# A change to a kernel

A Trainium2 kernel in raw Bass. Each change is traced through the code before it is run; then its result is given, and at the end why.

## The inputs

From the reference program:

~~~python
D_MODEL = 1024
BATCH = 1
SEQ = 1024
DEPTH = 1
HEAD_DIM = 64
DIL_GROUPS = ((128, 1), (512, 4), (2048, 16))
N_DIL_GROUPS = 3
A_HEADS_PER_GROUP = 4
A_HEADS = N_DIL_GROUPS * A_HEADS_PER_GROUP
A_WIDTH = A_HEADS * HEAD_DIM
A_OUT = A_HEADS_PER_GROUP * HEAD_DIM
SB_HEADS = 8
SB_WIDTH = SB_HEADS * HEAD_DIM
BLOCK = 128
ROPE_THETA = 10000.0
MEM_LEN = 256
X_HEADS = 4
X_HEAD_DIM = 128
X_WIDTH = X_HEADS * X_HEAD_DIM
D_FF = ((8 * D_MODEL // 3 + 127) // 128) * 128
CONV_WIDTH = 3
EPS = 1e-6
IN_COLS = 3 * A_WIDTH + 3 * SB_WIDTH + 2 * D_MODEL
CHUNK = 64
N_META = 16
Q_BLOCK = 128
NEG_INF = -1e30
ROPE_BASE = 10000.0
FOX_HEADS = 8
FOX_HEAD_DIM = D_MODEL // (2 * FOX_HEADS)
FOX_WIDTH = FOX_HEADS * FOX_HEAD_DIM
MLA_HEADS = 8
MLA_NOPE_DIM = 64
MLA_ROPE_DIM = 32
MLA_V_DIM = D_MODEL // (2 * MLA_HEADS)
MLA_Q_RANK = D_MODEL // 4
MLA_KV_RANK = D_MODEL // 8
MLA_QK_DIM = MLA_NOPE_DIM + MLA_ROPE_DIM
MLA_WIDTH = MLA_HEADS * MLA_V_DIM
D_IN = sum(IN_SPLITS)
def setup_inputs(seed=0):
    out = dict(first_inputs(seed))
    for name, value in second_inputs(seed + 1).items():
        if name != "x":
            out[name + "_2"] = value
    return out
def setup_inputs(seed=0):
    import zlib
    import numpy as np
    out = dict(_drawn_inputs(seed))
    spreads = {}
    factors = {'ln_mix_g': 3.94,
     'b_gate': 8.0,
     'ln_x_g': 8.0,
     'ln_mem_g': 8.0,
     'q_norm_2': 6.078,
     'kv_norm_2': 3.896,
     'ln_ffn_g': 5.76,
     'conv_b': 6.079}
    for name, (base, spread) in spreads.items():
        noise = np.random.default_rng([zlib.crc32(name.encode()), seed]).standard_normal(out[name].shape)
        drawn = base * np.exp(spread * noise) if base else spread * noise
        out[name] = __import__('jax').numpy.asarray(drawn.astype(out[name].dtype))
    for name, factor in factors.items():
        out[name] = (out[name] * factor).astype(out[name].dtype)
    return out
~~~

## The kernel

This version passes the check below. Parts that the changes do not touch are left out, as marked.

~~~python
from contextlib import ExitStack
import concourse.bass as bass
from concourse import mybir
F32 = mybir.dt.float32
F32R = mybir.dt.float32r
BF16 = mybir.dt.bfloat16
ACT = mybir.ActivationFunctionType
ALU = mybir.AluOpType
AX_X = mybir.AxisListType.X
P = 128
D = 1024
C = D // P
# ... lines 13 to 61 left out
    def unit(self, i, u):
        return self.u0 + i * self.units + u
# ... lines 64 to 82 left out
def a_order():
    out, unit = [], 0
    banks = [(g, u) for g in range(A_GROUPS) for u in range(4 if g < 2 else 2)]
    for h in range(2):
        for x, (g, u) in enumerate(banks):
# ... lines 88 to 97 left out
    for h in range(2):
        for x, (g, u) in enumerate(banks):
# ... lines 100 to 122 left out
def pair_order(metas=True):
    out, unit = ([("k", 0), ("v", 1), ("vtm", 2)], 3) if metas else ([], 0)
# ... lines 125 to 160 left out
    assert unit == (FOX_UNITS if metas else MLA_UNITS)
    return out
LAG = 3
MLA_UNITS, FOX_UNITS = 56, 59
# ... lines 165 to 168 left out
    out, unit = [], 0
# ... lines 170 to 177 left out
def program(nc, a, out):
# ... lines 179 to 203 left out
    st_fox = Stage(st_log, 1, list("wwwxoo") * 4, 4 * FOX_UNITS, 12)
# ... lines 205 to 215 left out
    with ExitStack() as ctx:
        def sem(name):
            return ctx.enter_context(nc.semaphore(name))
        def sb(name, shape, dt=F32, where=ctx):
            return where.enter_context(nc.sbuf_tensor(name, shape, dt))
# ... lines 221 to 231 left out
        identb = masks[:, 0, :]
        m_band = masks[:, 1:3, :].rearrange("p a b -> p (a b)")
        m_bandT = masks[:, 3:5, :].rearrange("p a b -> p (a b)")
        m_own, m_ownT = masks[:, 2, :], masks[:, 3, :]
        m_pair, m_pairT = masks[:, 5, :], masks[:, 6, :]
        m_sb = masks[:, 7, :]
# ... lines 238 to 248 left out
        shift_at = -(-nc.sbuf_base // 32) * 32
# ... lines 250 to 311 left out
                cv = [sb(f"conv_val{n}", [P, T], F32, s2) for n in range(2)]
                aH = sb("act_high", [P, 2, T], F32R, s2)
                aL = sb("act_low", [P, 2, T], F32R, s2)
        first.close()
        with ExitStack() as s:
            oT = sb("oT", [P, 8, T], F32, s)
            with ExitStack() as s2:
                lz, lx, lcs, one_row = (sb(n, [8, T + META], F32, s2) for n in ("lz", "lx", "lcs", "one_row"))
                cH = sb("decay_high", [8, T + META], F32R, s2)
                cL = sb("decay_low", [8, T + META], F32R, s2)
                kept = [sb(f"kept{n}", [P, D], F32, s2) for n in range(4)]
                g_fin = sb("fin_gain_rows", [P, D], F32, s2)
            with ExitStack() as s2:
                yF = sb("yF", [P, C, T], F32, s2)
                g_post = sb("post_gain_rows", [P, D], F32, s2)
            m3 = [sb(f"max_parts{h}", [P, NT, 3], F32, s) for h in range(2)]
            mN = [sb(f"minus_max{h}", [P, NT], F32, s) for h in range(2)]
            mtH = [sb(f"maxT_high{h}", [NT, P], F32R, s) for h in range(2)]
            mtL = [sb(f"maxT_low{h}", [NT, P], F32R, s) for h in range(2)]
            v_meta = sb("meta_values", [META, P], F32, s)
            vt_at = -(-nc.sbuf_base // 32) * 32
            uF = sb("uF", [P, T], F32, s)
            sb("values_meta_columns", [P, META], F32, s)
            dF = sb("dF", [P, T], F32, s)
            with ExitStack() as s2:
                p32 = sb("probs", [P, 2, HALF], F32, s2)
                VH = sb("v_high", [P, NT + 1, MW], F32R, s2)
                VL = sb("v_low", [P, NT + 1, MW], F32R, s2)
# ... lines 340 to 345 stand in the diff
                    cqH = sb("latent_q_high", [P, 2, T], F32R, s3)
                    sb("up_to_the_keys_end", [P, 2 * META], F32, s3)
# ... lines 348 to 353 stand in the diff
            t_ = nc.alloc_sbuf_tensor_at(name, shape, F32R, offset=over[0])
            over[0] += shape[1] * 4
            assert over[0] <= h_at + C * T * 4
            return t_
        PH = [over_h(f"probs_high{n}", [P, HALF]) for n in range(4)]
        PL = [over_h(f"probs_low{n}", [P, HALF]) for n in range(4)]
        q_at = over[0]
        QS = [over_h(f"query_high{h}", [P, T]) for h in range(2)]
        QX = [over_h(f"query_rows{h}", [P, T]) for h in range(2)]
        over[0] = q_at
        lat = nc.alloc_sbuf_tensor_at("latents", [P, 3, T + META], F32, offset=h_at)
        cqL = over_h("latent_q_low", [P, 2 * T])[:, :].rearrange("p (c t) -> p c t", c=2)
        rot_parts, rot_q = (nc.alloc_sbuf_tensor_at(n, [P, T], F32, offset=over[0] + k * T * 4)
                            for k, n in enumerate(("rotation_parts", "rotated_queries")))
        chunk = lambda t_, c, n: t_[:, c:c + 1, 0:n].rearrange("p a b -> p (a b)")
        QH, QL = ([[chunk(t_, 4 * s_ + h, T) for h in range(2)] for s_ in range(2)] for t_ in (NH, NL))
        KH, KL = ([[chunk(t_, 4 * s_ + 2 + h, T + META) for h in range(2)] for s_ in range(2)] for t_ in (NH, NL))
        x_in = [nc.alloc_sbuf_tensor_at(f"x_in{n}", [P, D], F32, offset=nl_at + n * D * 4) for n in range(NT)]
        rows_of = rows_in[0:2] + x_in + rows_in[2:3]
        ps = ctx.enter_context(nc.psum_tensor("ps", [P, 8, HALF], F32))
        pair = [ps[:, 2 * n:2 * n + 2, :].rearrange("p a b -> p (a b)") for n in range(2)]
        bank = [ps[:, 4 + n, :] for n in range(4)]
        turned_v = ps[:, 6:8, :].rearrange("p a b -> p (a b)")
        c_landed = sem("c_landed")
        c_ready = sem("c_ready")
        x_landed = [sem(f"x_landed{n}") for n in range(11)]
        id_landed, vecs_landed, eps_set, n_ss = (
            sem(x) for x in ("identity_landed", "vectors_landed", "eps_set", "n_row_squares_summed"))
# ... lines 382 to 387 left out
        unit_done = sem("unit_done")
# ... lines 389 to 420 left out
            sem(x) for x in ("rope2_landed", "q_nope_ready", "k_nope_ready", "rope_dve_step", "q_rope_ready",
                             "q_rope_high_ready", "m_qk_parts_ready"))
# ... lines 423 to 456 left out
        def wait_unit(eng, st, i, u):
            eng.wait_ge(unit_done, st.unit(i, u) + 1)
# ... lines 459 to 502 left out
        def square_at(name, c):
            sq_, nrm_ = NORMS[name][6:8]
            for n, group in enumerate(SUMMED.get(name, ())):
# ... lines 506 to 636 left out
        def busy(o, n):
            for _ in range(n):
                nc.tensor.matmul(o, identb, masks[:, 0:4, :].rearrange("p a b -> p (a b)"), start=True, stop=True)
# ... lines 640 to 643 left out
        def dense(pe, st, i, k, w, xh, xl, kc=C, width=T, ready=None, at=0, step=P, meta=None, parts=None,
# ... lines 645 to 648 left out
            part = lambda t, c: t[slot][:, at + c * step:at + c * step + P]
            if meta is not None:
                if ready is not None:
# ... lines 652 to 658 left out
            for h0 in range(0, width, HALF):
# ... lines 660 to 662 left out
                for c in range(kc):
                    if (h0, c) in between:
                        between[h0, c]()
                    if ready is not None and h0 == 0:
                        pe.wait_ge(parts or n_lo, ready + c + 1)
# ... lines 668 to 670 left out
        def dense_meta(pe, st, k, w, u):
# ... lines 672 to 674 left out
            for x in (2, 0, 1):
# ... lines 676 to 682 left out
                if x == 2:
                    mm.then_inc(unit_done, 1)
# ... lines 685 to 696 left out
        def dense2(pe, st, i, k, w, ready, parts=None, apart=1):
# ... lines 698 to 702 left out
            for c, x in order:
                pe.wait_ge(parts or n_lo, ready + c + 1)
# ... lines 705 to 711 left out
        def update(pe, st, i, k0, w0, xh, xl, kc, norm=None, last_half=None):
            per = C // kc
            for f in range(C):
                dense(pe, st, i, k0 + f, w0 + f // per, xh, xl, kc=kc, at=(f % per) * P, step=per * P,
# ... lines 716 to 761 left out
        G0, G, G1, F0, FFN, F1, GT0, GT, FOX, LAT, MLA, OUT = (
# ... lines 763 to 787 left out
        def _(sp):
# ... lines 789 to 809 left out
            for p in range(2):
                A = st_a[p]
                for g in range(A_GROUPS):
                    for n, first in enumerate((QA, KA, VA)):
# ... lines 814 to 823 left out
            with sp.Fori(0, SB.iters) as i:
                for q in range(2):
                    for n, first in enumerate((QB, KB, VB)):
# ... lines 827 to 867 left out
            sp.dma_start(g_fin[:, :], a["ln_f_g"].rearrange("(o d) -> o d", o=1).broadcast_to([P, D])).then_inc(g_rows, 16)
            for t in range(NT):
                wait_freed(sp, GT0, 0, 2 + t)
                sp.dma_start(scratch_t[t * P:(t + 1) * P, :], kept[t % 4][:, :]).then_inc(k_out[t % 4], 16)
            with sp.Fori(1, GT.iters) as i:
                gt_tiles(GT, i, i + 1)
            load_parts(sp, st_log, 0, 0, C, [(cols(0, 8, C), w_in2[:, :, FLOG:FLOG + 8])])
            def fox_tiles(pb):
                for n, first in enumerate((FQ, FK, FV)):
                    col = first + pb * P
                    load_tile(sp, FOX, 0, 3 * pb + n, (0, P, w_in2[:, :, col:col + P]))
            def maxima_rows(st, pb, rows):
                for h in range(2):
                    unit = [w[-1] for w in PO if w[:2] == ("mt", h)][0]
                    wait_unit_freed(sp, st, 0, FOX_UNITS * pb + unit)
                    for row_, part in ((rows[h][0], mtH), (rows[h][1], mtL)):
                        sp.dma_start(row_.bitcast(F32).rearrange("o (a b) -> o a b", b=P),
                                     part[h][:, :].bitcast(F32)).then_inc(p_rows[h], 16)
            fox_tiles(0)
            sp.wait_ge(k_set, 1)
            sp.wait_ge(l_spill, 32)
            for pb in range(4):
                sp.wait_ge(unit_done, FOX.unit(0, FOX_UNITS * pb))
                for h in range(2):
                    sp.dma_start(KX[h][HD:HD + 2, :].bitcast(F32), scratch_c[:, 2 * pb + h:2 * pb + h + 1, :]
                                 .rearrange("a b c -> a (b c)")).then_inc(kx_in[h], 16)
                if pb < 3:
                    fox_tiles(pb + 1)
                else:
                    for x in range(2):
                        load_tile(sp, LAT, 0, x, (0, P, w_in2[:, :, CQ + x * P:CQ + (x + 1) * P]))
                maxima_rows(FOX, pb, [(QX[h][ROWS:ROWS + 1, :], QX[h][ROWS + 1:ROWS + 2, :]) for h in range(2)])
            sp.dma_start(rope_m[0:64, :], a["rope_m"][0:64, :]).then_inc(rope2_in, 16)
            sp.dma_start(rope_m[64:96, :], a["rope_m"][96:P, :]).then_inc(rope2_in, 16)
            sp.dma_start(rope_m[96:P, :], a["rope_m"][96:P, :]).then_inc(rope2_in, 16)
            load_tile(sp, LAT, 0, 2, (0, P, w_in2[:, :, CKV:CKV + P]))
            load_parts(sp, LAT, 0, 3, C, [
                (cols(0, 32, C), w_in2[:, :, KR:KR + 32]), (cols(HD, 16, C), w_in2[:, :, KR + 16:KR + 32]),
                (cols(HD + 16, 16, C), w_in2[:, :, KR:KR + 16])])
            def mla_tiles(pm):
                uq = lambda h, f, w: w_uq[:, :, (2 * pm + h) * 96 + f:(2 * pm + h) * 96 + f + w]
                ukv = lambda h, f: w_ukv[:, (2 * pm + h) * P + f:(2 * pm + h) * P + f + HD]
                latent = lambda h: (lambda t: t[:, 256 + HD * h:256 + HD * h + HD])
                load_parts(sp, MLA, pm, 0, C + 2 + 10 * pm, [
                    (cols(0, HD, 2), uq(0, 0, HD)), (cols(HD, HD, 2), uq(1, 0, HD)),
                    (latent(0), ukv(0, 0)), (latent(1), ukv(1, 0))])
                load_parts(sp, MLA, pm, 1, C + 2 + 10 * pm + 3, [
                    (cols(0, 32, 2), uq(0, HD, 32)), (cols(32, 32, 2), uq(1, HD, 32)),
                    (cols(64, 16, 2), uq(0, 80, 16)), (cols(80, 16, 2), uq(0, 64, 16)),
                    (cols(96, 16, 2), uq(1, 80, 16)), (cols(112, 16, 2), uq(1, 64, 16)),
                    (latent(0), ukv(0, HD)), (latent(1), ukv(1, HD))])
            mla_tiles(0)
            for pm in range(4):
                if pm < 3:
                    mla_tiles(pm + 1)
                else:
                    for n in range(2):
                        load_tile(sp, OUT, 0, n, (0, D, w_o2[:, n:n + 1, :]))
                for h in range(2):
                    wait_unit_freed(sp, MLA, pm, m_turn[h])
                    for x, part in enumerate((mtH, mtL)):
                        sp.dma_start(QL[pm % 2][h][ROWS + x:ROWS + x + 1, :].bitcast(F32).rearrange("o (a b) -> o a b", b=P),
                                     part[h][:, :].bitcast(F32)).then_inc(p_rows[h], 16)
            for n in range(2, 16):
# ... lines 932 to 941 left out
        def _(pool):
# ... lines 943 to 990 left out
            for s_ in range(2):
                for h in range(2):
                    for n, (to, value) in enumerate(((KH, 1.0), (KL, 0.0), (QH, 0.0), (QL, 0.0))):
# ... lines 994 to 1020 left out
        def _(act):
# ... lines 1022 to 1102 left out
            with act.Fori(0, SB.iters) as i:
                for q in range(2):
# ... lines 1105 to 1118 left out
                    for n in range(24 + 2):
                        if n < 24:
                            c0 = sb_first(n)
                            x = xS[n % 4][:, c0:HALF]
                            act.wait_ge(unit_done, SB.unit(i, U + n) + 1)
# ... lines 1124 to 1279 left out
            def attend_act(st, i, q, pb, scale, k_u):
                U = FOX_UNITS * q
# ... lines 1282 to 1306 left out
            for pb in range(4):
                J, U = 6 * pb, FOX_UNITS * pb
                wait_done(act, FOX, 0, J)
                for h in range(2):
                    for o in (0, HD):
                        nc.scalar.activation(QS[h][o:o + HD, :], pair[FOX.slot(J)][HD * h:HD * h + HD, :],
                                             ACT.Copy, scale=HD ** -0.5).then_inc(f_qh, 1)
                wait_done(act, FOX, 0, J + 1)
                wait_unit(act, FOX, 0, U)
                for h in range(2):
                    for src, part in decay_keys(FOX, J + 1, U, slice(HD * h, HD * h + HD)):
                        nc.scalar.activation(part(KS[h][0:HD, :]), src, ACT.Copy).then_inc(f_kh, 1)
                wait_unit(act, FOX, 0, U + 1)
                act.wait_ge(p_o, pb + 1)
                last, first = third_parts(FOX, J + 2, U + 1, slice(0, P))
                nc.scalar.activation(last[1](vtF[:, :]), last[0], ACT.Copy).then_inc(unit_free[FOX.bank(U + 1)], 1)
                wait_done(act, FOX, 0, J + 2)
                nc.scalar.activation(first[1](vtF[:, :]), first[0], ACT.Copy).then_inc(job_free[FOX.slot(J + 2)], 1)
                values_high(FOX, 0, J + 3, pb)
                attend_act(FOX, 0, pb, pb, 1.0, J + 4)
# ... lines 1327 to 1454 left out
        def _(dve):
# ... lines 1456 to 1489 left out
            def link(ins):
                step[0] += 1
                ins.then_inc(a_dve, 1)
                dve.wait_ge(a_dve, step[0])
            dve.wait_ge(tile_done, KV.w0 + KV.iters * KV.tiles)
            for g in range(A_GROUPS):
                link(nc.vector.memset(vA[g][:, :, HD:P], 1.0))
            dve.wait_ge(spilled, 16)
            for g in range(A_GROUPS):
                for h in range(2):
                    link(nc.vector.memset(qA[g][h][HD * (1 - h):HD * (1 - h) + HD, :], 0.0))
            dve.wait_ge(rope_in, 32)
            def rope(A, p, k, dst, g):
# ... lines 1503 to 1507 left out
                link(nc.vector.tensor_tensor(rot2[:, :], rot2[:, :], sin_a[:, :], ALU.mult))
# ... lines 1509 to 1512 left out
                link(r)
# ... lines 1514 to 1542 left out
            def row(A, p, h):
                dve.wait_ge(a_rows[h], 48 * (p + 1))
                r0, r1, r2 = mrows
                link(nc.vector.tensor_tensor(r0.rearrange("o (a r) -> o r a", r=4), r0.rearrange("o (a r) -> o r a", r=4),
                                             r1.rearrange("o (r a) -> o r a", r=4), ALU.min))
                link(nc.vector.tensor_tensor(r0.rearrange("o (a r) -> o r a", r=16), r0.rearrange("o (a r) -> o r a", r=16),
                                             r2.rearrange("o (r a) -> o r a", r=16), ALU.min))
                link(nc.vector.tensor_copy(shift[h][HD:HD + 1, :], r0))
                nc.vector.tensor_tensor(shift[h][0:1, :], r0, shift[h][HD:HD + 1, :].bitcast(F32), ALU.subtract)\
                    .then_inc(a_row, 1)
            def gather(A, k, h, g):
# ... lines 1554 to 1563 left out
                link(r)
# ... lines 1565 to 1567 left out
            for p in range(2):
# ... lines 1569 to 1577 left out
                seq = a_order()
                for what in seq:
                    if what[0] == "p1":
                        _, h, g, u, unit = what
                        maxima(A, h, g, u, unit)
                    elif what[0] == "vt2":
                        values(A, p, 2)
                    elif what[0] == "mt":
                        turned(A, p, what[1], what[2])
                    elif what[0] == "row":
                        row(A, p, what[1])
                    elif what[0] == "pv" and what[3] == A_LAST[what[2]]:
                        dve.wait_ge(a_pv, 20 * p + what[4] + 1)
                        gather(A, 10 + 3 * what[1] + what[2], what[1], what[2])
                link(nc.vector.reciprocal(acc_d[:, :], acc_d[:, :]))
                dve.wait_ge(spilled, 16)
                link(nc.vector.tensor_tensor(yT[:, p, :], acc_u[:, :], acc_d[:, :], ALU.mult))
                nc.vector.sem_inc(a_y, 1)
            def soft_parts(n0, n):
                c0 = sb_first(n)
                dve.wait_ge(s_sp, n0 + n + 1)
                if n >= 3:
                    dve.wait_ge(s_tri, n0 + (n - 2))
                else:
                    dve.wait_ge(s_tri, n0)
                nc.vector.tensor_copy(spH[n % 3][:, c0:HALF], xS[n % 4][:, c0:HALF]).then_inc(s_hi, 1)
                dve.wait_ge(s_hi, n0 + n + 1)
                nc.vector.tensor_tensor(spL[n % 3][:, c0:HALF], xS[n % 4][:, c0:HALF],
                                        spH[n % 3][:, c0:HALF].bitcast(F32), ALU.subtract).then_inc(s_lo, 1)
# ... lines 1607 to 1612 stand in the diff
                    J, U = 5 * q, 24 * q
                    n0 = i * 48 + U + 4
                    dve.wait_ge(s_qh, i * 8 + (4 * q + 4))
                    for h in range(2):
                        rows = slice(HD * h, HD * h + HD)
                        r = nc.vector.scalar_tensor_tensor(sQL[h][rows, :], pair[SB.slot(J)][rows, :], HD ** -0.5,
                                                           sQ[h][rows, :].bitcast(F32), ALU.mult, ALU.subtract)
                    r.then_inc(job_free[SB.slot(J)], 1)
                    dve.wait_ge(s_kh, i * 6 + (3 * q + 3))
                    for h in range(2):
                        r = nc.vector.tensor_tensor(sK[h][HD:P, :], pair[SB.slot(J + 1)][HD * h:HD * h + HD, :],
                                                    sK[h][0:HD, :].bitcast(F32), ALU.subtract)
                    r.then_inc(job_free[SB.slot(J + 1)], 1)
                    dve.wait_ge(s_tri, n0)
                    dve.wait_ge(s_acc, n0)
                    for chain in range(4):
                        r = nc.vector.memset(accS[chain][:, :], 0.0)
                    r.then_inc(s_zero, 1)
                    dve.wait_ge(s_zero, i * 2 + q + 1)
                    wait_done(dve, SB, i, J + 3)
                    nc.vector.tensor_copy(vS[:, :, :].rearrange("p a b -> p (a b)"), pair[SB.slot(J + 3)])\
                        .then_inc(job_free[SB.slot(J + 3)], 1)
                    for n in range(1, 24 + 1):
                        if n >= 1:
                            m = n - 1
                            c0 = sb_first(m)
                            dve.wait_ge(s_l, n0 + m + 1)
                            x = xS[m % 4][:, c0:HALF]
                            nc.vector.scalar_tensor_tensor(x, bank[SB.bank(U + m)][:, c0:HALF], 0.0, x,
# ... lines 1642 to 1774 left out
                    wait_done(dve, LG, 0, 0)
                r = nc.vector.tensor_scalar(dst, src, vecs[0:8, V_BF:V_BF + 1], -1.0, ALU.add, ALU.mult)
                r.then_inc(unit_free[LG.bank(0)] if src.shape[1] == META else job_free[LG.slot(0)], 1)
            wait_freed(dve, LG, 0, 0)
            nc.vector.sem_inc(l_dve, 1)
            nc.vector.scalar_tensor_tensor(lx[:, :], lz[:, :], -1.0, lz[:, :], ALU.mult, ALU.min).then_inc(l_dve, 1)
            dve.wait_ge(l_act, 2)
            nc.vector.scalar_tensor_tensor(lz[:, :], lz[:, :], 0.0, lx[:, :], ALU.max, ALU.add).then_inc(l_cs, 1)
            dve.wait_ge(l_cs, 1)
            nc.vector.tensor_tensor_scan(lcs[:, :], one_row[:, :], lz[:, :], 0.0, ALU.mult, ALU.add).then_inc(l_cs, 1)
            dve.wait_ge(l_cs, 2)
            nc.vector.tensor_copy(cH[:, :], lcs[:, :]).then_inc(l_hl, 1)
            dve.wait_ge(l_hl, 1)
            nc.vector.tensor_tensor(cL[:, :], lcs[:, :], cH[:, :].bitcast(F32), ALU.subtract).then_inc(l_hl, 1)
            dve.wait_ge(l_spill, 32)
            for n in range(4):
                dve.wait_ge(k_out[n], 32)
            for h in range(2):
                nc.vector.memset(m3[h][:, :, :], NEG)
                nc.vector.memset(KX[h][HD:P, :].bitcast(F32), 1.0)
                nc.vector.memset(QX[h][HD:P, :].bitcast(F32), 0.0)
            def query_low(pb):
                x = pair[FOX.slot(6 * pb)]
                dve.wait_ge(f_qh, pb * 4 + 4)
                for h in range(2):
                    r = nc.vector.scalar_tensor_tensor(QX[h][0:HD, :], x[HD * h:HD * h + HD, :], HD ** -0.5,
                                                       QS[h][0:HD, :].bitcast(F32), ALU.mult, ALU.subtract)
                r.then_inc(job_free[FOX.slot(6 * pb)], 1)
            query_low(0)
# ... lines 1804 to 1809 stand in the diff
                dve.wait_ge(p_vh, pb + 1)
                dst = lambda v_: v_[:, 0:NT, :].rearrange("p t (s d) -> p t s d", s=3)[:, :, 0:3:2, :]
                nc.vector.tensor_tensor(dst(VL), pair[st.slot(k)].rearrange("p (t s d) -> p t s d", s=2, d=HD),
                                        dst(VH).bitcast(F32), ALU.subtract).then_inc(job_free[st.slot(k)], 1)
            def attend_dve(st, i, q, pb, out_chunk):
                U = FOX_UNITS * q
                def denominators(h, k_u):
                    dve.wait_ge(p_pv, pb * 28 + (14 * (h + 1) + 4))
                    dve.wait_ge(p_o, pb + 1)
                    nc.vector.tensor_copy(dF[HD * h:HD * h + HD, :],
                                          pair[st.slot(k_u + h)][HD * (1 - h):HD * (1 - h) + HD, :]).then_inc(p_den, 1)
                k_u = out_chunk[1]
                for what in PO:
                    if what[0] == "vtm":
                        b = st.bank(U + 2)
                        wait_unit(dve, st, i, U + 2)
                        dst = lambda v_: v_[0:META, NT, :].rearrange("p (s d) -> p s d", s=3)[:, 0:3:2, :]
                        src = bank[b][0:META, 0:P].rearrange("p (s d) -> p s d", s=2)
                        nc.vector.tensor_copy(dst(VH), src).then_inc(p_vm, 1)
                        dve.wait_ge(p_vm, pb + 1)
                        nc.vector.tensor_tensor(dst(VL), src, dst(VH).bitcast(F32), ALU.subtract)\
                            .then_inc(unit_free[b], 1)
                    elif what[0] == "lo":
                        n = what[1]
                        half, j = BLOCKS[n % 14]
                        c0 = (j % 4) * P if j >= 0 and j // 4 == half else 0
                        rows = META if j < 0 else P
                        unit = P2_UNIT[n]
                        wait_unit_freed(dve, st, i, U + unit)
# ... lines 1839 to 1844 left out
                    elif what[0] in ("p1", "p1two"):
# ... lines 1846 to 1848 left out
                        if what[0] == "p1two":
                            for t, at, n in TWO:
                                r = nc.vector.tensor_reduce(m3[h][:, t, 0:1], bank[b][:, at:at + n], AX_X, ALU.max)
# ... lines 1852 to 1880 left out
            for pb in range(4):
                J, U = 6 * pb, FOX_UNITS * pb
                if pb:
                    query_low(pb)
                wait_freed(dve, FOX, 0, J)
                for h in range(2):
                    dve.wait_ge(f_kh, pb * 6 + (3 * h + 3))
                    for n, (src, part) in enumerate(decay_keys(FOX, J + 1, U, slice(HD * h, HD * h + HD))):
                        r = nc.vector.tensor_tensor(part(KS[h][HD:P, :]), src, part(KS[h][0:HD, :].bitcast(F32)), ALU.subtract)
                        if h and n == 1:
                            r.then_inc(unit_free[FOX.bank(U)], 1)
                    r.then_inc(f_kl, 1) if h == 0 else r.then_inc(job_free[FOX.slot(J + 1)], 1)
                    if h == 0:
                        dve.wait_ge(f_kl, pb + 1)
                    else:
                        wait_freed(dve, FOX, 0, J + 1)
                    nc.vector.tensor_copy(KX[h][0:HD, :], KS[h][0:HD, :]).then_inc(f_qk, 1)
                low_values(FOX, 0, J + 3, pb)
                attend_dve(FOX, 0, pb, pb, (pb, J + 4))
# ... lines 1900 to 2005 left out
            for pm in range(4):
                pb, seen = pm + 4, 0
                for what in PM:
# ... lines 2009 to 2031 left out
                    elif what[0] in ("p1", "p1two"):
# ... lines 2033 to 2035 left out
                        if what[0] == "p1two":
                            for t, at, n in TWO:
                                r = nc.vector.tensor_reduce(m3[h][:, t, 0:1], bank[b][:, at:at + n], AX_X, ALU.max)
# ... lines 2039 to 2099 left out
        def _(pe):
# ... lines 2101 to 2114 left out
            for i in range(4):
                dense(pe, KV, 0, i, i, MH, ML, width=MEM, ready=None if i else NORM["mem"][2])
# ... lines 2117 to 2130 left out
            for p in range(2):
# ... lines 2132 to 2156 left out
                for what in a_order():
                    if what[0] == "p1":
# ... lines 2159 to 2163 left out
                        for x in range(per):
# ... lines 2165 to 2168 left out
                            elif t % (NT // A_DIL[g]) == 0:
                                o, ks, mk = b[:, x * 256 + P:x * 256 + 256], t * P, m_own
# ... lines 2171 to 2173 left out
                            mm = nc.tensor.matmul(o, identb, mk, start=False, stop=True)
                        mm.then_inc(unit_done, 1)
                    elif what[0] == "vt2":
                        turn_values(2)
                    elif what[0] == "mt":
# ... lines 2179 to 2181 left out
                        nc.tensor.transpose(bank[A.bank(unit)][0:24, 0:P], mA[h][:, :], ident).then_inc(unit_done, 1)
                    elif what[0] == "p2":
# ... lines 2184 to 2190 left out
                        for x in range(per):
# ... lines 2192 to 2203 left out
                            nc.tensor.matmul(o, identb, mk, start=False, stop=False)
                            mm = nc.tensor.matmul(o.rearrange("p (r a) -> p r a", r=2) if g == 2 else o,
                                                  sel[:, :], sh, start=False, stop=True)
                        mm.then_inc(unit_done, 1)
# ... lines 2208 to 2219 left out
                        lt = NT // A_DIL[g]
                        y = pair[A.slot(k)]
                        for x in range(per):
                            t = per * u + x
                            v_ = vA[g][:, t, 0:P] if h == 0 else vA[g][:, t, HD:MW]
                            own = pA[m % 3][:, x * P:(x + 1) * P] if g == 2 else pA[m % 3][:, x * 256:x * 256 + P]
                            mm = nc.tensor.matmul(y[:, t * P:(t + 1) * P], v_, own,
                                                  start=(g == 2 or t % lt == 0), stop=True, skip_group_check=True)
                            if g < 2 and t % lt != lt - 1:
                                mm = nc.tensor.matmul(y[:, (t + 1) * P:(t + 2) * P], v_,
                                                      pA[m % 3][:, x * 256 + P:x * 256 + 256],
                                                      start=True, stop=False, skip_group_check=True)
                        mm.then_inc(a_pv, 1)
            with pe.Fori(0, SB.iters) as i:
                for q in range(2):
                    J, U = 5 * q, 24 * q
                    n0 = i * 48 + U + 4
                    for w in range(3):
                        dense(pe, SB, i, J + w, 3 * q + w, NH, NL)
                    def scores(n):
                        h, half, j, chain, step = SBU[n]
                        c0 = sb_first(n)
                        wait_bank(pe, SB, i, U + n)
                        ks, qs = slice(j * P, (j + 1) * P), slice(half * HALF + c0, (half + 1) * HALF)
                        o = bank[SB.bank(U + n)]
                        diag = j // 4 == half
                        nc.tensor.matmul(o[:, c0:HALF], sK[h][:, ks], sQ[h][:, qs], start=True, stop=False,
                                         skip_group_check=True)
# ... lines 2248 to 2254 stand in the diff
                        h, half, j, chain, step = SBU[n]
                        c0 = (j % 4) * P if j // 4 == half else 0
                        o = bank[SB.bank(U + n)]
                        pe.wait_ge(s_lo, n0 + n + 1)
                        nc.tensor.matmul(o[:, c0:HALF], triR[:, :], spH[n % 3][:, c0:HALF], start=False, stop=False,
                                         skip_group_check=True)
                        mm = nc.tensor.matmul(o[:, c0:HALF], triR[:, :], spL[n % 3][:, c0:HALF], start=False,
                                              stop=not step, skip_group_check=True)
                        if step:
                            before = [m for m in range(n) if SBU[m][3] == chain][-1]
                            lo = c0 + P if j // 4 == half else 0
                            pe.wait_ge(s_acc, n0 + before + 1)
                            mm = nc.tensor.matmul(o[:, lo:HALF], neg_ones, accS[chain][:, lo:HALF], start=False,
                                                  stop=True, skip_group_check=True)
                        mm.then_inc(s_tri, 1)
                    def products(n):
                        h, half, j, chain, step = SBU[n]
                        c0 = (j % 4) * P if j // 4 == half else 0
                        wait_unit_freed(pe, SB, i, U + n)
                        r0 = HD * h
                        nc.tensor.matmul(pair[SB.slot(J + 4)][r0:r0 + HD, half * HALF + c0:(half + 1) * HALF],
                                         vS[:, j, r0:r0 + HD], aS[n % 3][:, c0:HALF], start=(step == 0),
                                         stop=(j == 0), skip_group_check=True).then_inc(s_pv, 1)
                    wait_freed(pe, SB, i, J)
                    wait_freed(pe, SB, i, J + 1)
                    pe.wait_ge(s_set, 1)
                    scores(0)
                    scores(1)
# ... lines 2283 to 2301 left out
            def branches(st, i, k, w):
                dense(pe, st, i, k, w, YH[:, 0:2, :], YL[:, 0:2, :], kc=2)
                dense(pe, st, i, k + 1, w, YH[:, 2:6, :], YL[:, 2:6, :], kc=4, at=256)
# ... lines 2305 to 2318 left out
            for p in range(2):
# ... lines 2320 to 2325 left out
                for what in XO:
                    kind, h, x, unit = what
                    if kind == "s":
# ... lines 2329 to 2333 left out
                        mm.then_inc(unit_done, 1)
                    elif kind == "t":
                        pe.wait_ge(x_scl, 8 * p + 4 * h + 2 * x + 2)
                        for j in range(2):
# ... lines 2338 to 2341 left out
                            mm.then_inc(unit_done, 1)
# ... lines 2343 to 2366 left out
            norm_pe(pe, "fin", 6)
            dense2(pe, GT0, 0, 0, 0, NORM["fin"][2])
            for t in range(NT):
                wait_pair(pe, GT0, 0, 2 + t)
                for c in range(C):
                    mm = nc.tensor.transpose(pair[GT0.slot(2 + t)][:, c * P:(c + 1) * P], hT[:, c, t * P:(t + 1) * P],
                                             ident)
                mm.then_inc(job_done, 1)
            norm_pe(pe, "prem")
            with pe.Fori(0, GT.iters) as i:
                for x in range(2):
                    dense(pe, GT, i, x, x, NH, NL)
            pe.wait_ge(n_lo, NORM["prem"][2] + C)
            wait_bank(pe, st_log, 0, 0)
            dense(pe, st_log, 0, 0, 0, NH, NL, meta=(bank[st_log.bank(0)], 0, unit_done))
            def attend_pe(st, i, q, pb, first_pass, second_pass, m_q, m_k, k_v, k_u, ready, rows_gap):
                U = FOX_UNITS * q
                def passes(o, parts, more):
                    for n, (l, r) in enumerate(parts):
                        mm = nc.tensor.matmul(o, l, r, start=(n == 0), stop=(n == len(parts) - 1 and not more))
                    return mm
                for what in PO:
                    if what[0] in ("k", "v", "vtm", "lo"):
                        continue
                    h, unit = what[1], what[-1]
                    b = bank[st.bank(U + unit)]
                    if what[0] == "p1two":
                        ready(h)
# ... lines 2395 to 2401 stand in the diff
                        k, n = KEY_CUTS[t][c]
                        wait_bank(pe, st, i, U + unit)
# ... lines 2404 to 2410 stand in the diff
                        wait_bank(pe, st, i, U + unit)
                        nc.tensor.transpose(b[0:NT, 0:P], mN[h][:, :], ident).then_inc(unit_done, 1)
                    elif what[0] == "p2":
                        _, h, half, j, n, unit = what
                        wait_bank(pe, st, i, U + unit)
                        if n == 0:
                            busy(bank[st.bank(U + unit)], rows_gap)
                        pe.wait_ge(p_rows[h], pb * 32 + 32)
                        own = j >= 0 and j // 4 == half
                        c0 = (j % 4) * P if own else 0
                        ks, rows = (slice(0, META), META) if j < 0 else (slice(META + j * P, META + (j + 1) * P), P)
# ... lines 2422 to 2428 stand in the diff
                        if n % 14 == 0:
                            wait_pair(pe, st, i, k_u + h)
                            if h == 0:
                                wait_freed(pe, st, i, k_v)
                                wait_unit_freed(pe, st, i, U + 2)
                        pe.wait_ge(p_lo, pb * 28 + (n + 3))
                        c0 = (j % 4) * P if j >= 0 and j // 4 == half else 0
                        vc = slice(0, P) if h == 0 else slice(HD, MW)
                        rows, t = (META, NT) if j < 0 else (P, j)
                        o = pair[st.slot(k_u + h)][:, half * HALF + c0:(half + 1) * HALF]
                        ph, pl = (t_[n % 4][0:rows, c0:HALF] for t_ in (PH, PL))
                        nc.tensor.matmul(o, VH[0:rows, t, vc], ph, start=(j < 0), stop=False)
                        nc.tensor.matmul(o, VH[0:rows, t, vc], pl, start=False, stop=False)
                        nc.tensor.matmul(o, VL[0:rows, t, vc], ph, start=False, stop=(j == 3 + 4 * half)).then_inc(p_pv, 1)
            for pb in range(4):
                J, U = 6 * pb, FOX_UNITS * pb
                dense(pe, FOX, 0, J, 3 * pb, NH, NL)
                dense_meta(pe, FOX, J + 1, 3 * pb + 1, U)
                dense_meta(pe, FOX, J + 2, 3 * pb + 2, U + 1)
                wait_unit_freed(pe, FOX, 0, U + 1)
                wait_bank(pe, FOX, 0, U + 2)
                nc.tensor.transpose(bank[FOX.bank(U + 2)][0:META, 0:P], vtF[:, T:T + META], ident).then_inc(unit_done, 1)
                wait_pair(pe, FOX, 0, J + 3)
                for t in (6, 7, 0, 1, 2, 3, 4, 5):
                    if t == 0:
                        wait_freed(pe, FOX, 0, J + 2)
                    mm = nc.tensor.transpose(pair[FOX.slot(J + 3)][:, t * P:(t + 1) * P], vtF[:, t * P:(t + 1) * P], ident)
                mm.then_inc(job_done, 1)
                def ready(h):
                    pe.wait_ge(f_qk, pb * 2 + (h + 1))
                    pe.wait_ge(kx_in[h], pb * 16 + 16)
# ... lines 2460 to 2466 stand in the diff
                for c in range(C):
                    mm = three(bank[LAT.bank(0)][:, 0:META], WH[slot][:, c * P:(c + 1) * P], WL[slot][:, c * P:(c + 1) * P],
                               NH[:, c, T:T + META], NL[:, c, T:T + META], c == 0, c == C - 1)
                mm.then_inc(unit_done, 1)
            dense(pe, LAT, 0, 0, 0, NH, NL)
            dense(pe, LAT, 0, 1, 1, NH, NL)
            wait_bank(pe, LAT, 0, 0)
            dense(pe, LAT, 0, 2, 2, NH, NL, meta=(bank[LAT.bank(0)], 0, l_meta), between={
                (0, 4): lambda: norm_sums(pe, "q", 0), (HALF, 0): lambda: norm_sums(pe, "q", 1),
                (HALF, 6): lambda: norm_rows(pe, "q")})
            dense(pe, LAT, 0, 3, 3, NH, NL, between={
                (0, 4): lambda: norm_sums(pe, "kv", 0), (HALF, 1): rope_meta, (HALF, 3): lambda: norm_rows(pe, "kv"),
                (HALF, 6): lambda: norm_sums(pe, "kvm", 0)})
            def m_project(pm, j):
                o = m_slot(pm, j)
                before = {QN: (m_free[VN], pm), QP: (m_free[QN], pm + 1), KN: (m_free[QP], pm + 1),
                          KVM: (m_free[KN], pm + 1), VN: (m_free[KVM], pm + 1)}[j]
                if pm == 0:
                    before = {QN: (job_free[LAT.slot(2)], LAT.jobs_before(0, 2) + 1),
                              QP: (job_free[LAT.slot(3)], LAT.jobs_before(0, 3) + 1),
                              KN: (m_free[QN], 1), KVM: (m_free[QP], 1), VN: (m_free[KN], 1)}[j]
                    pe.wait_ge(n_lo, {QN: NORM["q"][2] + 2, QP: NORM["q"][2] + 2, KN: NORM["kv"][2] + 1,
                                      KVM: NORM["kvm"][2] + 1, VN: NORM["kv"][2] + 1}[j])
                pe.wait_ge(*before)
                s0, s1 = MLA.tile(pm, 0) % 2, MLA.tile(pm, 1) % 2
                if j in (QN, KN):
                    pe.wait_ge(w_ready, MLA.tile(pm, 0) + 1)
                else:
                    pe.wait_ge(w_ready, MLA.tile(pm, 1) + 1)
# ... lines 2496 to 2525 left out
            for pm in range(4):
# ... lines 2527 to 2532 left out
                def passes(o, parts, more):
                    for n, (l, r) in enumerate(parts):
# ... lines 2535 to 2542 left out
                for what in PM:
# ... lines 2544 to 2547 left out
                    if what[0] == "p1two":
# ... lines 2549 to 2553 left out
                        for t, at, n in TWO:
                            passes(b[:, at:at + n], first_pass(h, slice(t * P, (t + 1) * P), slice(0, n)), True)
                            mm = nc.tensor.matmul(b[:, at + n - P:at + n], identb, m_mla, start=False, stop=True)
                        mm.then_inc(unit_done, 1)
                    elif what[0] == "p1":
# ... lines 2559 to 2565 left out
                        if own:
                            mm = nc.tensor.matmul(b[:, n - P:n], identb, m_mla, start=False, stop=True)
                        mm.then_inc(unit_done, 1)
                    elif what[0] == "mt":
                        pe.wait_ge(p_neg, pb * 2 + (h + 1))
                        wait_bank(pe, MLA, pm, unit)
                        nc.tensor.transpose(b[0:NT, 0:P], mN[h][:, :], ident).then_inc(unit_done, 1)
                    elif what[0] == "p2":
# ... lines 2574 to 2583 left out
                        if own:
                            mm = nc.tensor.matmul(b[:, c0:c0 + P], identb, m_mlaT, start=False, stop=True)
                        mm.then_inc(unit_done, 1)
# ... lines 2587 to 2652 left out
        np.eye(P, dtype=np.float32),
# ... lines 2654 to 2667 left out
    rope_m = np.where(r[:, None] >= 96, np.sin(ang) * sign, np.cos(ang)).astype(np.float32)
# ... lines 2669 to 2684 left out
~~~

## The check

Each version is built for the chip and then run in the instruction-level simulator with its race detector on. The run must end, and the outputs must be finite and agree with the reference within bounds. A version can fail by a data race, a semaphore race, a deadlock, NaN or inf, wrong values, a read of memory that it has not written, or a refusal by the build. The simulator fills memory that was never written with NaN and refuses most reads of bytes that still belong to an earlier tile.

## Change 1, to the kernel above

~~~diff
--- before.py
+++ after.py
@@ -340,6 +340,7 @@
                 with ExitStack() as s3:
                     KS = [sb(f"key_parts{h}", [P, T + META], F32R, s3) for h in range(2)]
                     KX = [sb(f"key_rows{h}", [P, T + META], F32R, s3) for h in range(2)]
+                    own_masks = sb("own_masks", [P, 3, P], F32R, s3)
                 with ExitStack() as s3:
                     kvH = sb("latent_kv_high", [P, 1, T + META], F32R, s3)
                     kvL = sb("latent_kv_low", [P, 1, T + META], F32R, s3)
@@ -348,6 +349,7 @@
                     rope_m = sb("rope_m", [P, T + META], F32, s3)
         vtF = nc.alloc_sbuf_tensor_at("vtF", [P, T + META], F32, offset=vt_at)
         pX = [nc.alloc_sbuf_tensor_at(f"pX{n}", [P, 4, MEM], F32, offset=shift_at + n * T * 4) for n in range(2)]
+        sb_masks = nc.alloc_sbuf_tensor_at("sb_masks", [P, 2, P], F32R, offset=shift_at)
         sQL = [nc.alloc_sbuf_tensor_at(f"sb_query_low{h}", [P, T], F32R, offset=h_at + (6 + h) * T * 4) for h in range(2)]
         over = [h_at]
         def over_h(name, shape):
@@ -1607,6 +1609,8 @@
             link(nc.vector.memset(sQL[0][HD:P, :].bitcast(F32), 0.0))
             link(nc.vector.memset(sQL[1][0:HD, :].bitcast(F32), 0.0))
             link(nc.vector.tensor_copy(triR[:, :], neg_tri))
+            link(nc.vector.tensor_copy(sb_masks[:, 0, :], identb))
+            link(nc.vector.tensor_copy(sb_masks[:, 1, :], m_sb))
             nc.vector.sem_inc(s_set, 1)
             with dve.Fori(0, SB.iters) as i:
                 for q in range(2):
@@ -1804,6 +1808,8 @@
             nc.vector.memset(VL[:, :, HD:P].bitcast(F32), 0.0)
             nc.vector.memset(VH[:, :, HD:P].bitcast(F32), 1.0).then_inc(l_dve, 1)
             dve.wait_ge(l_dve, 4)
+            for n, m_ in enumerate((identb, m_own, m_ownT)):
+                nc.vector.tensor_copy(own_masks[:, n, :], m_)
             nc.vector.memset(QX[0][HD:HD + 2, :].bitcast(F32), 1.0)
             nc.vector.memset(QX[1][HD:HD + 2, :].bitcast(F32), 1.0).then_inc(k_set, 1)
             def low_values(st, i, k, pb):
@@ -2248,7 +2254,7 @@
                         mm = nc.tensor.matmul(o[:, c0:HALF], sKH[:, ks], sQL[h][:, qs], start=False, stop=not diag,
                                               skip_group_check=True)
                         if diag:
-                            mm = nc.tensor.matmul(o[:, c0:c0 + P], identb, m_sb, start=False, stop=True,
+                            mm = nc.tensor.matmul(o[:, c0:c0 + P], sb_masks[:, 0, :], sb_masks[:, 1, :], start=False, stop=True,
                                                   skip_group_check=True)
                         mm.then_inc(unit_done, 1)
                     def sums(n):
@@ -2395,7 +2401,7 @@
                         wait_bank(pe, st, i, U + unit)
                         for t, at, n in TWO:
                             passes(b[:, at:at + n], first_pass(h, slice(t * P, (t + 1) * P), slice(0, n)), True)
-                            mm = nc.tensor.matmul(b[:, at + n - P:at + n], identb, m_q, start=False, stop=True)
+                            mm = nc.tensor.matmul(b[:, at + n - P:at + n], own_masks[:, 0, :], m_q, start=False, stop=True)
                         mm.then_inc(unit_done, 1)
                     elif what[0] == "p1":
                         t, c = what[2], what[3]
@@ -2404,7 +2410,7 @@
                         own = c == len(KEY_CUTS[t]) - 1
                         mm = passes(b[:, 0:n], first_pass(h, slice(t * P, (t + 1) * P), slice(k, k + n)), own)
                         if own:
-                            mm = nc.tensor.matmul(b[:, n - P:n], identb, m_q, start=False, stop=True)
+                            mm = nc.tensor.matmul(b[:, n - P:n], own_masks[:, 0, :], m_q, start=False, stop=True)
                         mm.then_inc(unit_done, 1)
                     elif what[0] == "mt":
                         pe.wait_ge(p_neg, pb * 2 + (h + 1))
@@ -2422,7 +2428,7 @@
                         qs = slice(half * HALF + c0, (half + 1) * HALF)
                         mm = passes(b[0:rows, c0:HALF], second_pass(h, ks, qs), own)
                         if own:
-                            mm = nc.tensor.matmul(b[:, c0:c0 + P], identb, m_k, start=False, stop=True)
+                            mm = nc.tensor.matmul(b[:, c0:c0 + P], own_masks[:, 0, :], m_k, start=False, stop=True)
                         mm.then_inc(unit_done, 1)
                     elif what[0] == "pv":
                         _, h, half, j, n = what
@@ -2460,7 +2466,7 @@
                 attend_pe(FOX, 0, pb, pb,
                           lambda h, qs, ks: ((QS[h][:, qs], KS[h][:, ks]), (QX[h][0:ROWS, qs], KX[h][0:ROWS, ks])),
                           lambda h, ks, qs: ((KS[h][:, ks], QS[h][:, qs]), (KX[h][:, ks], QX[h][:, qs])),
-                          m_own, m_ownT, J + 3, J + 4, ready, 4)
+                          own_masks[:, 1, :], own_masks[:, 2, :], J + 3, J + 4, ready, 4)
             def rope_meta():
                 slot = (LAT.w0 + 3) % 2
                 pe.wait_ge(l_mfree, 1)
~~~

### Trace

1. The hunks, in order.
 - Hunk 1: a new tile `own_masks` [128, 3, 128] F32R, after `KS` and `KX` in their `s3`.
 - Hunk 2: `sb_masks` [128, 2, 128] F32R at fixed offset `shift_at`, where `pX[0]` also lies.
 - Hunk 3: before `s_set`, DVE copies `identb` and `m_sb` into `sb_masks`.
 - Hunk 4: before `k_set`, DVE copies `identb`, `m_own`, `m_ownT` into `own_masks[:, 0..2, :]`.
 - Hunk 5: the SB diagonal matmul takes `sb_masks` for both operands.
 - Hunks 6, 7, 8: in `attend_pe`, the `p1two`, `p1` and `p2` mask matmuls take `own_masks[:, 0, :]` as stationary operand.
 - Hunk 9: FOX passes `own_masks[:, 1, :]` and `own_masks[:, 2, :]` as `m_q` and `m_k`.
 No semaphore is added and no PSUM bank changes.

2. Operand legality. Both matmul operands become F32R in SBUF, like `KS`/`QS` in the same accumulation group. Slices such as `own_masks[:, 0, :]` are [128, 128], with 128 output columns, within one bank. The copies are VectorE writes from SBUF to SBUF starting at partition 0. The group's start and stop flags are unchanged. Nothing here is refused by a printed rule.

3. `sb_masks`, first write against first read. Both copies go through `link`, which increments `a_dve` and makes DVE wait for it. Only then comes `nc.vector.sem_inc(s_set, 1)`. PE does `pe.wait_ge(s_set, 1)` before `scores(0)`, and the diagonal matmul sits in `scores`. The write is therefore complete before the first read. The copies are made once, while the loop reads them in all iterations.

4. `sb_masks`, shared bytes. Its 1024 bytes per partition lie at the start of the 4096-byte `pX[0]`. Does an earlier reader of the shift region remain live? The A loop's group-A second pass reads a shift operand `sh` on PE. DVE waits `dve.wait_ge(a_pv, 20 * p + what[4] + 1)` for the last pv of each head and group, after the A second passes. The Trainium skill's TensorE page says matmuls complete in program order, so those reads are over. `pX` belongs to the later cross-attention, whose PE work follows the SB loop in the queue. The tile allocations around `shift_at` and the exact `pX` writer lines are left out, so no finding is drawn here.

5. `own_masks`, first write against first read. DVE writes the three planes before the two `QX` memsets, the second of which increments `k_set`. PE's first FOX use is `p1two`, after `ready(h)`: `pe.wait_ge(f_qk, pb * 2 + (h + 1))`. The `f_qk` increment rides on the `KX` copy, much later in the DVE queue, after DVE waits on `f_kh`, `f_kl` and others. DVE's queue is strict FIFO, and an increment on a later completed instruction follows these copies. The three copies write disjoint planes. The first read sees written data.

6. Position of `own_masks`, counted in 4-byte words per partition from the base of `s3`. With T = 1024 and META = 16, each key tile has 1040 words. `KS` takes 0 to 2080 and `KX` 2080 to 4160. `own_masks` then takes 3 × 128 = 384 words, 4160 to 4544.

7. The next `with ExitStack() as s3` starts at the same base once the first closes. Its tiles are `kvH` 1040, `kvL` 1040, `cqH` 2 × 1024 = 2048, and the pad `sb("up_to_the_keys_end", [P, 2 * META], F32, s3)` 32. Their sum is 4160, exactly the keys' end, as the pad's name says. By line numbers, 340 to 345 are the first `with` through `kvL`, 346 is `cqH`, 347 the pad and 348 `rope_m`. So `rope_m` begins at word 4160 and runs to 5200. All of `own_masks` overlays the first 384 columns of `rope_m`. Peak space does not grow, because `rope_m` already reached further than 4544.

8. Who writes `rope_m`, and after which wait? On SP, the FOX loop ends at pb = 3 with two LAT tile loads and `maxima_rows(FOX, pb, ...)`. Directly after the loop comes `sp.dma_start(rope_m[0:64, :], a["rope_m"][0:64, :])`, then two more covering partitions 64 to 96 and 96 to 128. All columns are written, and no wait stands between `maxima_rows` and these DMAs.

9. What does `maxima_rows` guarantee? For h = 0, then h = 1, it does `wait_unit_freed` on unit 59 * 3 + the `mt` unit, so DVE has taken the transposed maxima. It then issues two DMAs for that head, each adding 16 to `p_rows[h]`. SP does not wait for those DMAs, nor for any pv or p2 unit of pb = 3 that comes after the h = 1 `mt` unit in PE's queue.

10. Which reads of `own_masks` are still due? In `p2` PE waits `pe.wait_ge(p_rows[h], pb * 32 + 32)`, for pb = 3 a value of 128. For h = 1 that count is reached only once the two row DMAs just issued by SP have landed. So every h = 1 `p2` unit of pb = 3 runs after those row DMAs. The blocks with `own` true then execute `nc.tensor.matmul(b[:, c0:c0 + P], own_masks[:, 0, :], m_k, ...)`, reading words 4160 to 4288 and 4416 to 4544 on all partitions.

11. Could something hold the `rope_m` DMAs back until these matmuls are done? SP issues them as soon as it has issued the h = 1 rows, before the reads can even begin. Completion of the `p_rows` DMAs does not order the `rope_m` DMAs against PE: the Trainium skill's DMA page says DMAs on one engine's queue are not completion-ordered, and nothing makes PE's mask read precede the issue. PE does not wait on `rope2_in` there either. The writes and reads are thus unordered on every schedule.

12. Was this ordered before the change? Formerly these reads went to `identb` and `m_ownT` in `masks`, while `rope_m` lay just past `KX`, so the early load touched no live FOX data. The pad existed for that. For pb = 0, 1 and 2 the masks stay intact; the conflict arises at pb = 3. The MLA phase uses its own `identb`, `m_mla` and `m_mlaT`, so later code does not read `own_masks`.

13. Weighing. The `sb_masks` path closes as far as printed lines show. The `own_masks` copies are ordered before use. The certain fault is the three `rope_m` DMAs writing over `own_masks` while PE's last FOX second pass still needs it. Cosines or sines in place of identity and mask could also spoil values, but the race detector meets the unordered pair first. The forecast is a data race in SBUF between the `rope_m` load and the FOX pb = 3 mask matmuls.

Verdict before the run: it fails with a data race (chance of passing: 3 in 100).

### Result

The version failed with a data race.

~~~text
RaceCondition: Single-core race (core 0)
WRITE(rope_m) without proper synchronization with prior op READ(own_masks) which is PE instruction #10601, but this WRITE is only synchronized with PE instructions through #10586. The current op is SDMA packets on HWDGE queue of SP (qSPDynamicHW) engines 0,1,2,3,4,5,6,7,8,9,10,11,12,13,14,15 (#226 on engine 0).
Prior Instruction I-15685 :  PE Matmult out=[dt.float32@ps_set+3456:[[4096, 128], [1, 128]]] in=[dt.float32r@own_masks_set+256:[[384, 128], [1, 128]], dt.float32r@own_masks_set:[[384, 128], [1, 128]]] start_tensor_calc=False stop_tensor_calc=True tile_size=(128, 128) tile_position=(0, 0)  update:S[unit_done]++1
Current Instruction I-573 :  SP DMACopy out=[dt.float32@rope_m_set:[[1040, 64], [1, 1040]]] in=[dt.float32@in_rope_m_set:[[1040, 64], [1, 1040]]] queue=qSPDynamicHW mode=Copy oob_is_err=True cce_op=AluOpType.bypass single_packet=False ant_dge_precooked=False  update:S[rope2_landed]+=16
~~~

## Trying a fix

Steps 7 to 11 found it: SP's `rope_m` DMA I-573 overwrites `own_masks` under PE's `unit_done` matmul #10601, while SP is synchronized only through PE #10586. A wait before the three loads must cover every FOX unit; moving the tile would cost unprinted space.

~~~diff
--- before.py
+++ after.py
@@ -900,4 +900,5 @@
                         load_tile(sp, LAT, 0, x, (0, P, w_in2[:, :, CQ + x * P:CQ + (x + 1) * P]))
                 maxima_rows(FOX, pb, [(QX[h][ROWS:ROWS + 1, :], QX[h][ROWS + 1:ROWS + 2, :]) for h in range(2)])
+            sp.wait_ge(unit_done, FOX.unit(0, FOX_UNITS * 4))
             sp.dma_start(rope_m[0:64, :], a["rope_m"][0:64, :]).then_inc(rope2_in, 16)
             sp.dma_start(rope_m[64:96, :], a["rope_m"][96:P, :]).then_inc(rope2_in, 16)
~~~

`FOX.unit(0, FOX_UNITS * 4)` is the count once all 236 FOX units are done, so every `own_masks` read precedes the three loads. The remaining FOX work needs nothing SP issues later: its rows and the first two LAT tiles are already issued, so no cycle of waits appears. Later PE increments of `unit_done` follow the counted ones in queue order. No space changes. A hidden fault later in LAT or MLA is the remaining risk. Chance of passing: 91 in 100.

The patched version passed the check.

The run confirms that this wait orders the three `rope_m` loads after the mask matmuls, and that no second fault shows in the simulator; the patched version was not run on a chip. It cures the fault and keeps the whole change. It gives up the overlap of the `rope_m` loads with the last FOX second pass, and the LAT loads that SP issues after them now stand behind the same wait; how far those could overlap before rests on left-out lines. No other place needs mending in the printed lines.

## Why change 1 failed

The rule, from the message and the code: a write over reused bytes needs an order after the last read of them. Before the change these matmuls read `identb` and `m_ownT` in `masks`, outside `rope_m`. A chip could give wrong results too: the Trainium skill's overview calls unsynchronised access to the same memory a real hazard, and the matmul could read table values. That is not run.

The trace in hindsight. The forecast was right. Steps 7 to 11 decided it: the 4160-word sum, the DMAs without a wait and the late `p2` reads all recount correctly, and the wait value 3 × 32 + 32 = 128 holds.

Step 11's "before the reads can even begin" is a timing guess. The printed lines show only that the two are unordered, which suffices. Step 10's choice of h = 1 is sound for those units, though the message does not say which head its matmul belongs to. Step 12's reason for the pad is also a guess.

Step 4 rests partly on left-out lines around `shift_at`. The patched version keeps `sb_masks` there and passes, so that overlay raised no fault in the simulator.

To carry over. When a tile is added at the end of a scoped allocation, add up the next scope from the same base to see whose bytes it now shares, and check that every write into those bytes, by a DMA or an engine, is ordered after all of the new tile's reads.
